# A change to a kernel

A Trainium2 kernel in raw Bass. Each change is traced through the code before it is run; then its result is given, and at the end why.

## The inputs

From the reference program:

~~~python
D_MODEL = 1024
BATCH = 1
SEQ = 256
DEPTH = 2
DEC_BATCH = 8
DEC_SEQ = 1
PAST_LEN = 2048
PAGE_SIZE = 128
MIX_DIM = 2 * D_MODEL
RWKV_DIM = MIX_DIM // 2
RWKV_HEAD = 64
RWKV_HEADS = RWKV_DIM // RWKV_HEAD
DECAY_LORA = 64
AAA_LORA = 64
GATE_LORA = 160
RWKV_PROJ = 3 * RWKV_DIM + DECAY_LORA + AAA_LORA + GATE_LORA
RWKV_GN_EPS = 64e-5
SC_DIM = MIX_DIM // 4
SC_WIDTH = 3
SC_PROJ = 3 * SC_DIM
SSM_DIM = MIX_DIM // 4
SSM_HEADDIM = 64
SSM_HEADS = SSM_DIM // SSM_HEADDIM
SSM_GROUPS = 2
SSM_STATE = 128
SSM_CONV = 4
SSM_CONV_DIM = SSM_DIM + 2 * SSM_GROUPS * SSM_STATE
SSM_PROJ = SSM_DIM + SSM_CONV_DIM + SSM_HEADS
SSD_CHUNK = 128
IN_COLS = RWKV_PROJ + SC_PROJ + SSM_PROJ
D_FF = 2816
NORM_EPS = 1e-6
kernel_name = 'hymba_rwkv7_shortconv_mamba2_macaron_step'
~~~

The reference program's inputs, by name, type and shape:

~~~text
x_prompt: float32 [1, 256, 1024]
x_sample: float32 [8, 1, 1024]
state_rwkv_shift: float32 [2, 8, 3360]
state_rwkv_wkv: float32 [2, 8, 16, 64, 64]
state_sc_buf: float32 [2, 8, 2, 512]
state_ssm_conv: float32 [2, 8, 3, 1024]
state_ssm: float32 [2, 8, 8, 64, 128]
norm_ffn1: float32 [2, 1024]
ffn1_w_in: float32 [2, 1024, 5632]
ffn1_w_out: float32 [2, 2816, 1024]
norm_mix: float32 [2, 1024]
w_in: float32 [2, 1024, 6440]
rwkv_mu: float32 [2, 3360]
rwkv_w0: float32 [2, 1024]
rwkv_w2: float32 [2, 64, 1024]
rwkv_a0: float32 [2, 1024]
rwkv_a2: float32 [2, 64, 1024]
rwkv_g2: float32 [2, 160, 1024]
rwkv_k_k: float32 [2, 1024]
rwkv_k_a: float32 [2, 1024]
rwkv_r_k: float32 [2, 16, 64]
rwkv_ln_w: float32 [2, 1024]
rwkv_ln_b: float32 [2, 1024]
sc_conv_w: float32 [2, 3, 512]
sc_norm: float32 [2, 512]
ssm_conv_w: float32 [2, 4, 1024]
ssm_conv_b: float32 [2, 1024]
ssm_dt_bias: float32 [2, 8]
ssm_A_log: float32 [2, 8]
ssm_D: float32 [2, 8]
ssm_norm: float32 [2, 512]
w_out: float32 [2, 2048, 1024]
norm_ffn2: float32 [2, 1024]
ffn2_w_in: float32 [2, 1024, 5632]
ffn2_w_out: float32 [2, 2816, 1024]
norm_final: float32 [1024]
~~~

## The kernel

This version passes the check below. Parts that the changes do not touch are left out, as marked.

~~~python
from contextlib import ExitStack
import numpy as np
import concourse.bass as bass
from concourse import mybir
F32 = mybir.dt.float32
F32R = mybir.dt.float32r
ALU = mybir.AluOpType
ACT = mybir.ActivationFunctionType
AX = mybir.AxisListType
P = 128
D = 1024
T = 256
NS = 8
N = T + NS
# ... lines 15 to 22 left out
SC = 512
ST = SC // P
SC_PROJ = 3 * SC
SSM_PROJ = 512 + 1024 + 8
IN_COLS = RWKV_PROJ + SC_PROJ + SSM_PROJ
MT = 2 * KT
C = 64
NCH = T // C
NORM_EPS = 1e-6
GN_EPS = 64e-5
DECAY = float(np.exp(-0.5))
LN_SCALE = 2.0 ** 20
LEVELS = (2, 4, 8, 16, 32)
ROWS_A = (("norm_mix", 8), ("norm_ffn2", 8), ("rwkv_mu", 27), ("rwkv_w0", 8), ("rwkv_a0", 8),
          ("rwkv_k_k", 8), ("rwkv_k_a", 8), ("rwkv_r_k", 8), ("rwkv_ln_w", 8), ("rwkv_ln_b", 8))
ROWS_B = (("sc_conv_w", 12), ("sc_norm", 4), ("ssm_conv_w", 32), ("ssm_conv_b", 8), ("ssm_norm", 4))
COL = {}
for _rows, _base in ((ROWS_A, 0), (ROWS_B, P)):
    _at = _base
    for _name, _n in _rows:
        COL[_name] = _at
        _at += _n
NCOLS = P + sum(n for _, n in ROWS_B)
def shape_constants():
    i = np.arange(P)
    same = (i[:, None] // C) == (i[None, :] // C)
    parts = {}
    parts["ident"] = np.eye(P)
    parts["mean"] = np.full((P, P), 1.0 / D)
    parts["head"] = same * 1.0
    j, k = i[:, None] % C, np.arange(C)[None, :]
    parts["cau2"] = np.concatenate([j < k, j <= k], 1) * 1.0
    parts["eye2"] = (j == k) * 1.0
    def level_t(b):
        return (k // (2 * b) == j // (2 * b)) & (k % (2 * b) >= b) & (j % (2 * b) < b)
    parts["first"] = level_t(1) * 1.0
    parts["levels"] = np.concatenate([level_t(b) for b in LEVELS], 1) * 1.0
    t = np.arange(T)
    parts["neg"] = np.concatenate([np.where(t[None, :] >= i[:, None], 0.0, -1e30),
                                   np.where(i[None, :] >= i[:, None], 0.0, -1e30)], 1)
    parts["scan"] = np.tile((np.arange(C + 1) > 0) * 1.0, NCH)[None, :].repeat(P, 0)
    at, where = 0, {}
    for name, a in parts.items():
        where[name] = (at, a.shape[1])
        at += a.shape[1]
    return np.concatenate(list(parts.values()), 1).astype(np.float32), where
CONST_WHERE = shape_constants()[1]
def head_rows(pe, out, ident, m, rows):
    for o in range(2):
        mm = pe.matmul(out[o * HS:(o + 1) * HS], ident[0:8, 2 * m + o:2 * m + o + 1].to_broadcast([8, HS]), rows, start=True, stop=True)
    return mm
class Part:
    def __init__(self, program):
        self.program = program
        self.slot = next(program, None)
    def go(self, slot):
        while self.slot is not None and self.slot <= slot:
            self.slot = next(self.program, None)
    def finish(self):
        while self.slot is not None:
            self.slot = next(self.program, None)
class Stage:
    def __init__(self, nc, tag):
        self.nc, self.tag, self.ctx, self.sems, self.named = nc, tag, ExitStack(), [], {}
    def __enter__(self):
        return self
    def sem(self, name):
        s = self.ctx.enter_context(self.nc.semaphore(f"{self.tag}_{name}"))
        self.sems.append(s)
        return s
    def s(self, name):
        if name not in self.named:
            self.named[name] = self.sem(name)
        return self.named[name]
    def sb(self, name, shape, dt=F32):
        return self.ctx.enter_context(self.nc.sbuf_tensor(f"{self.tag}_{name}", shape, dt))
    def __exit__(self, *exc):
        if exc[0] is None:
            with self.nc.Block() as block:
                @block.gpsimd
                def _(pool):
                    numbers = sorted(s.num for s in self.sems)
                    starts = [n for n in numbers if n - 1 not in numbers]
                    ends = [n + 1 for n in numbers if n + 1 not in numbers]
                    for first, end in zip(starts, ends):
                        pool.sem_clear(range(first, end))
        self.ctx.close()
class Stream:
    RING = 4
    def __init__(self, st, kp, pieces, halves, raw_ring=4, on_dve=None, buffers=None, resident=(), made=None):
        self.pieces, self.halves, self.raw_ring, self.resident = pieces, halves, raw_ring, resident
        self.made, self.skip = made, 0 if made is None else 1
        if buffers is None:
            self.raw = [st.sb(f"raw{i}", [P, kp, 2 * P]) for i in range(raw_ring)]
            self.hi = [st.sb(f"hi{i}", [P, kp, P], F32R) for i in range(self.RING)]
            self.lo = [st.sb(f"lo{i}", [P, kp, P], F32R) for i in range(self.RING)]
        else:
            self.raw, self.hi, self.lo = buffers
        self.loaded = [st.sem(f"raw_loaded{i}") for i in range(raw_ring)]
        self.hi_ready = st.sem("hi_ready")
        self.lo_ready = [st.sem("lo_ready_pool"), st.sem("lo_ready_dve")]
        self.used = st.sem("half_used")
# ... lines 125 to 132 left out
    def load(self, sp, p):
        if p >= self.raw_ring + len(self.resident):
            n = max(self.last[q] for q in range(p - self.raw_ring + 1)) + 1
            sp.wait_ge(self.hi_ready, n - self.skip)
            for eng in range(2):
                if self.on_dve[self.skip:n].count(eng):
                    sp.wait_ge(self.lo_ready[eng], self.on_dve[self.skip:n].count(eng))
# ... lines 140 to 147 left out
    def split_hi(self, act, n):
        if n >= len(self.halves):
            return
        p, _, w, k = self.halves[n]
# ... lines 152 to 156 left out
    def split_lo(self, eng, n):
        if n >= len(self.halves):
            return
        _, _, w, k = self.halves[n]
# ... lines 161 to 163 left out
    def product(self, pe, n, out, x_hi, x_lo, start=True, stop=True, ready=None, part=None):
        _, _, w, k = self.halves[n]
        if n < self.skip:
            hi, lo = self.made
        else:
            pe.wait_ge(self.hi_ready, n + 1 - self.skip)
            pe.wait_ge(self.lo_ready[self.on_dve[n]], self.on_dve[self.skip:n + 1].count(self.on_dve[n]))
# ... lines 171 to 191 left out
class Env:
    def const(self, name):
        at, n = CONST_WHERE[name]
        return self.cst[:, at:at + n]
    def col(self, name, i=0, n=1):
        return self.cols[:, COL[name] + i:COL[name] + i + n]
class Norm(Follower):
    def __init__(self, st, env, tag, gain, bank, h_hi, h_lo, rs, sq, rt, x_ready=None):
        self.env, self.gain, self.bank, self.x_ready = env, gain, bank, x_ready
        self.h_hi, self.h_lo, self.rs, self.sq, self.rt = h_hi, h_lo, rs, sq, rt
        sem = lambda name: st.sem(f"{tag}_{name}")
# ... lines 203 to 223 left out
    def pe_mean(self, pe):
        pe.wait_ge(self.folded, 3)
        pe.matmul(self.env.ps[:, self.bank, 0:N], self.env.const("mean"), self.sq[:, 0], start=True, stop=True).then_inc(self.summed, 1)
    def act_root(self, act):
        act.wait_ge(self.summed, 1)
        act.activation(self.rt[:], self.env.ps[:, self.bank, 0:N], ACT.Sqrt, bias=self.env.eps[:, 0:1]).then_inc(self.rooted, 1)
# ... lines 230 to 238 left out
    def __init__(self, st, env, layer, x_ready=None):
        self.env, self.layer, self.x_ready = env, layer, x_ready
# ... lines 241 to 282 left out
class Ffn:
    def __init__(self, st, env, tag, ws, base, norm, place, bank_free, following=None, side=None, mean_after=1, h_made=False):
        self.env, self.ws, self.base, self.norm, self.bank_free = env, ws, base, norm, bank_free
        self.following, self.side, self.mean_after, self.h_made = following, side, mean_after, h_made
        at = 0
        self.buf = {}
        for name, shape, dt in FFN_BUFFERS:
            self.buf[name] = place(f"{tag}_{name}", at, shape, dt)
            at += 4 * shape[1] * shape[2]
        sem = lambda name: st.sem(f"{tag}_{name}")
# ... lines 293 to 330 left out
        ws, base, buf, env, rs = self.ws, self.base, self.buf, self.env, self.norm.rs
# ... lines 332 to 383 left out
        ws, base, env, norm = self.ws, self.base, self.env, self.norm
# ... lines 385 to 411 left out
class Vectors:
    def __init__(self, st, env, layer, d, place, at):
        self.env = env
# ... lines 415 to 449 left out
    def pe(self, pe):
        env, ps = self.env, self.env.ps
        ident = env.const("ident")
        nb = sum(n for _, n in ROWS_B)
        pe.wait_ge(self.landed, 16 * len(self.loads))
        pe.transpose(ps[:, 4, 0:P], self.rows[:, 0, :], ident)
        pe.transpose(ps[:, 4, P:P + nb], self.rows[0:nb, 1, :], ident[0:nb, 0:nb])
        for m in range(XT):
            pe.transpose(ps[:, 5, m * NS:(m + 1) * NS], self.shift[:, m * P:(m + 1) * P], ident[0:NS, 0:NS])
        for m in range(ST):
            pe.transpose(ps[:, 4, 256 + m * 16:256 + (m + 1) * 16], self.scb[:, m * P:(m + 1) * P], ident[0:16, 0:16])
        for m in range(8):
            pe.transpose(ps[:, 5, 256 + m * 24:256 + (m + 1) * 24], self.conv[:, m * P:(m + 1) * P], ident[0:24, 0:24])
        for m in range(4):
            mm = head_rows(pe, ps[:, 4, 384 + m:384 + m + 1], ident, m, env.heads[:, 2:3])
        mm.then_inc(self.turned, 1)
    def dve(self, dve):
        env, ps = self.env, self.env.ps
        nb = sum(n for _, n in ROWS_B)
# ... lines 469 to 482 left out
def load_stage(nc, env, d):
    with Stage(nc, "load") as st:
# ... lines 485 to 492 left out
        with nc.Block() as block:
            @block.sync
            def _(sp):
                sp.dma_start(env.cst[:, 0:P], d["cst"][:, 0:P]).then_inc(cst_in, 16)
# ... lines 497 to 500 left out
                sp.dma_start(env.cst[:, P:], d["cst"][:, P:]).then_inc(rest_in, 16)
# ... lines 502 to 504 left out
            def _(pool):
# ... lines 506 to 508 left out
            def _(pe):
# ... lines 510 to 512 left out
                pe.transpose(env.ps[:, KT - 1, N:N + n], gains[:], env.const("ident")[0:n, 0:n]).then_inc(gains_turned, 1)
                pe.wait_ge(rows_in, 32)
                for k in range(KT):
                    if k == KT - 1:
                        pe.wait_ge(gains_copied, 1)
                    for a in range(2):
                        pe.transpose(env.ps[:, k, a * P:(a + 1) * P], xp[:, a, k * P:(k + 1) * P], env.const("ident"))
                    pe.transpose(env.ps[:, k, T:N], xs[:, k * P:(k + 1) * P],
                                 env.const("ident")[0:NS, 0:NS]).then_inc(turned, 1)
            @block.scalar
            def _(act):
# ... lines 524 to 528 left out
            def _(dve):
# ... lines 530 to 540 left out
class Final(Follower):
    def __init__(self, st, env, d, x_ready):
        self.env, self.d, self.x_ready = env, d, x_ready
# ... lines 544 to 548 left out
        env = self.env
# ... lines 550 to 555 left out
        env = self.env
# ... lines 557 to 562 left out
    def pe_turn(self, pe, k):
        env, ident = self.env, self.env.const("ident")
        pe.wait_ge(self.gained, k + 1)
        for a in range(2):
            mm = pe.transpose(env.ps[:, 4 + 2 * a + k // 4, k % 4 * P:(k % 4 + 1) * P], env.fin_x[:, k, a * P:(a + 1) * P], ident)
        mm.then_inc(self.turned, 1)
    def pe_side(self, pe, i):
        env, ident = self.env, self.env.const("ident")
# ... lines 571 to 575 left out
        def sample(k):
            mm = pe.transpose(env.ps[0:NS, k // 4, k % 4 * P:(k % 4 + 1) * P], env.fin_x[:, k, T:N], ident)
# ... lines 578 to 585 left out
        mean = env.const("mean")[:, 0:1]
# ... lines 587 to 590 left out
        env = self.env
# ... lines 592 to 599 left out
        env = self.env
# ... lines 601 to 608 left out
        env, y = self.env, self.d["y_prompt"][0].rearrange("(a p) f -> a p f", p=P)
# ... lines 610 to 637 left out
def front_stage(nc, env, mix, layer, d):
    with Stage(nc, f"front{layer}") as st:
        s, ps, at = st.s, env.ps, mix.place
        ident, mean, head = env.const("ident"), env.const("mean"), env.const("head")
        neg = env.const("neg")
        half = (slice(0, HS), slice(HS, P))
        A, B, CB, DB, EB = 3, 4, 5, 6, 7
# ... lines 645 to 651 left out
        for kind, c0, first, count in (("xbc", X0, 0, 8), ("rwkv", 24 * P, 24, 2), ("z", Z0, 0, 4), ("x", SC0 + 1024, 0, 4),
                                       ("c", SC0 + 512, 0, 4), ("b", SC0, 0, 4), ("rwkv", 8 * P, 8, 8), ("rwkv", 0, 0, 8),
                                       ("rwkv", 16 * P, 16, 8)):
            for i in range(0, count, 2):
# ... lines 656 to 676 left out
        tok = at("tok_cum_dt", 72768, [P, 4, 8])
# ... lines 678 to 692 left out
        norm1 = Norm(st, env, "ffn1", lambda k: env.gains[:, layer * KT + k:layer * KT + k + 1], EB, env.in_hi, env.in_lo,
# ... lines 694 to 702 left out
        with nc.Block() as block:
            @block.sync
            def _(sp):
# ... lines 706 to 736 left out
            def _(pool):
# ... lines 738 to 775 left out
            def _(act):
                def gates(p):
# ... lines 778 to 792 left out
                    act.activation(mix.g[:, p], ps[:, EB, 0:N], ACT.Copy).then_inc(s("lora_read"), 1)
                def side(act):
# ... lines 795 to 799 left out
                    for slot in range(2, 12):
# ... lines 801 to 810 left out
                        if slot == 9:
                            act.wait_ge(s("tok_ps"), 1)
                            act.activation(tok[:], ps[:, A, 0:32].rearrange("p (a h) -> p a h", a=4), ACT.Copy).then_inc(s("tok_in"), 1)
# ... lines 814 to 844 left out
                    for m in range(4):
# ... lines 846 to 850 left out
                        for b in range(NS):
                            act.activation(outer[:, b], ps[:, B + b // 4, (b % 4) * P:(b % 4 + 1) * P], ACT.Copy,
                                           scale=xs_dt[:, m, b:b + 1]).then_inc(s("outer_in"), 1)
                        if m == 0:
                            act.wait_ge(s("hfin_ps"), 1)
                            act.activation(btok[:].rearrange("p c g n -> p (c g n)"), ps[:, EB, :], ACT.Copy).then_inc(s("hfin_done"), 1)
                            act.wait_ge(s("hfin_done"), 1)
# ... lines 858 to 921 left out
            def _(dve):
# ... lines 923 to 928 left out
                def shift_samples(m, count):
                    dve.wait_ge(kept, order.index(m + count - 1) + 1)
                    if m == 24:
                        dve.wait_ge(kept, 3)
                    dve.tensor_tensor(mix.xs[:, m:m + count, T:N], mix.xs[:, m:m + count, T:N], env.shift[:, m:m + count],
                                      ALU.add).then_inc(samples, 1)
                def evict(n, kind, m):
                    bank = ps[:, n % 3, 0:N]
                    dve.wait_ge(ws.used, base + n + 1)
                    if kind in ("rwkv", "tail"):
# ... lines 939 to 942 left out
                        if kind == "tail":
                            dve.tensor_tensor(dt[:], bank[32:40], rs[32:40], ALU.mult).then_inc(s("dt_in"), 1)
                        dve.tensor_tensor(prev[0:w, q % 2, 1:1 + N], bank[0:w], rs[0:w], ALU.mult).then_inc(evicted, 1)
# ... lines 946 to 950 left out
                    dve.tensor_tensor(dst, bank, rs[:], ALU.mult).then_inc(evicted, 1)
# ... lines 952 to 969 left out
                def side(dve):
# ... lines 971 to 1003 left out
                    for c in range(2):
                        dve.tensor_tensor(xdt[:, c], ps[:, B + c, :].rearrange("p (h e) -> p h e", h=8),
                                          tok[:, 2 + c].unsqueeze(2).to_broadcast([P, 8, HS]), ALU.mult).then_inc(s("xdt_done"), 1)
                    for j in range(4):
                        yield 14 + 2 * j
                        for h in (2 * j, 2 * j + 1):
# ... lines 1010 to 1013 left out
                            dve.scalar_tensor_tensor(out=seg[:, h % 2, 0:T], in0=ps[:, A, c0:c0 + T], scalar=tok[:, 0, h:h + 1],
                                                     in1=neg[:, 0:T], op0=ALU.subtract, op1=ALU.add).then_inc(s("seg_done"), 1)
                            dve.scalar_tensor_tensor(out=seg[:, h % 2, T:384], in0=ps[:, A, c0 + P:c0 + T], scalar=tok[:, 1, h:h + 1],
                                                     in1=neg[:, T:384], op0=ALU.subtract, op1=ALU.add).then_inc(s("seg_done"), 1)
                            dve.tensor_copy(lastc[:, h:h + 1], ps[:, A, c0 + T - 1:c0 + T]).then_inc(s("row_read"), 1)
                        if j == 3:
                            dve.wait_ge(s("row_read"), 8)
                            dve.tensor_tensor(dend[:], lastc[:].unsqueeze(1).to_broadcast([P, 2, 8]), tok[:, 0:2],
# ... lines 1022 to 1032 left out
                    for m in range(4):
                        dve.scalar_tensor_tensor(out=ym[:, m, 0:T], in0=xa[:, m, 0:T], scalar=env.dcol[:, m:m + 1],
                                                 in1=ps[:, B + m // 2, (m % 2) * T:(m % 2) * T + T], op0=ALU.mult,
# ... lines 1036 to 1075 left out
                    dve.tensor_scalar(sc_root[:], ps[:, EB, 0:N], D / SC, NORM_EPS, ALU.mult, ALU.add).then_inc(s("sc_read"), 1)
# ... lines 1077 to 1088 left out
                    for g in range(2):
                        dve.wait_ge(s("ssm_ms"), g + 1)
                        dve.tensor_scalar(root[:, g], ps[:, B + g, 0:N], D / 256, NORM_EPS, ALU.mult, ALU.add).then_inc(s("ssm_read"), 1)
                    def cumulate(p):
# ... lines 1093 to 1096 left out
                        dve.tensor_tensor_scan(mix.cum[:, p].rearrange("p c t -> p (c t)"), env.const("scan"),
# ... lines 1098 to 1101 left out
                    def weigh_bonus(p):
# ... lines 1103 to 1107 left out
                        dve.scalar_tensor_tensor(out=rk[:, p % 2], in0=r[:, p], scalar=env.col("rwkv_r_k", p), in1=k[:, p],
                                                 op0=ALU.mult, op1=ALU.mult).then_inc(s("rk_done"), 1)
# ... lines 1110 to 1119 left out
                    for slot in range(40, 52):
                        yield slot
                        if slot < 44:
                            for p in (2 * slot - 80, 2 * slot - 79):
                                dve.wait_ge(s("norm_ps"), p + 1)
                                dve.tensor_scalar(nrm[:, p], ps[:, B + p % 2, 0:N], 1e-24, None, ALU.max).then_inc(s("norm_max"), 1)
                        if slot in (45, 47, 50, 51):
                            for p in {45: (0, 1), 47: (2, 3), 50: (4, 5), 51: (6, 7)}[slot]:
                                dve.wait_ge(s("bonus_ps"), p + 1)
                                dve.wait_ge(samples, 4 + p)
                                dve.tensor_tensor(mix.bonus[:, p], v[:, p], ps[:, B + p % 2, 0:N], ALU.mult).then_inc(s("bonus_done"), 1)
# ... lines 1131 to 1170 left out
            def _(pe):
                def row_broadcast(bank, g, bc, h):
                    for q in range(4):
                        c = T + 4 * h + q
                        mm = pe.matmul(ps[:, bank, q * P:(q + 1) * P], xa[:, 4 + 2 * bc + g, c:c + 1].to_broadcast([P, P]), ident,
                                       start=True, stop=True)
                    return mm
                def side(pe):
                    yield 8
                    pe.wait_ge(s("cum_done"), 1)
                    for c in range(2):
                        pe.transpose(ps[:, A, 8 * c:8 * c + 8], cum[:, c * P:(c + 1) * P], ident[0:8, 0:8])
                        mm = pe.transpose(ps[:, A, 16 + 8 * c:24 + 8 * c], dt[:, c * P:(c + 1) * P], ident[0:8, 0:8])
                    mm.then_inc(s("tok_ps"), 1)
                    pe.wait_ge(s("xa_done"), 4)
                    for c in range(2):
                        for m in range(4):
                            mm = pe.transpose(ps[:, B + c, m * P:(m + 1) * P], xa[:, m, c * P:(c + 1) * P], ident)
# ... lines 1189 to 1192 left out
                    for c in range(2):
                        for g in range(2):
                            mm = pe.transpose(ps[:, A, (2 * c + g) * P:(2 * c + g + 1) * P], xa[:, 4 + g, c * P:(c + 1) * P], ident)
# ... lines 1196 to 1200 left out
                    for j in range(5):
# ... lines 1202 to 1206 left out
                            pe.wait_ge(s("seg_done"), 4 * j)
                        for h in (2 * j, 2 * j + 1):
                            if h < 8:
                                mm = pe.matmul(ps[:, A, (h % 2) * T:(h % 2 + 1) * T], ident[0:8, h:h + 1].to_broadcast([8, P]), cum[:],
                                               start=True, stop=True)
                        if j < 4:
                            mm.then_inc(s("row_ps"), 1)
                        yield 14 + 2 * j
                        for h in (2 * j - 2, 2 * j - 1):
                            if h < 0:
                                continue
                            if h == 0:
                                pe.wait_ge(s("xdt_done"), 2)
                            pe.wait_ge(s("score_done"), h + 1)
                            y = ps[half[h % 2], B + h // 4, (h // 2 % 2) * T:(h // 2 % 2) * T + T]
                            pe.matmul(y, xdt[:, 0, h], score[:, h % 2, 0:T], start=True, stop=False, skip_group_check=True)
                            pe.matmul(y[:, P:T], xdt[:, 1, h], score[:, h % 2, T:384], start=False, stop=True,
                                      skip_group_check=True).then_inc(s("y_ps"), 1)
                    yield 23
                    pe.wait_ge(s("das_exp"), 1)
                    pe.wait_ge(s("das_dt"), 1)
                    pe.wait_ge(s("score_done"), 8)
                    for m in range(4):
                        mm = head_rows(pe, ps[:, DB, 16 * m:16 * m + 16], ident, m, das[:])
                    mm.then_inc(s("spread_ps"), 1)
                    for g in range(2):
                        yield 25 + 6 * g
                        if g == 0:
                            pe.wait_ge(s("y_done"), 4)
                            pe.wait_ge(s("xa_smp"), 1)
                        else:
                            pe.wait_ge(s("outer_in"), 2 * NS)
                        for h in range(2):
                            mm = row_broadcast(B + h, g, 0, h)
                        mm.then_inc(s("bc_ps"), 1)
                        yield 26 + 6 * g
                        if g == 0:
                            pe.wait_ge(s("xde_done"), 2)
                            for m in range(4):
                                for c in range(2):
                                    mm = pe.matmul(ps[:, EB, m * P:(m + 1) * P], xdt[:, c, 2 * m:2 * m + 2].rearrange("p h e -> p (h e)"),
                                                   btok[:, c, m // 2], start=c == 0, stop=c == 1)
                            mm.then_inc(s("hfin_ps"), 1)
                            pe.wait_ge(s("row_read"), 8)
                            pe.wait_ge(s("spread_in"), 1)
                        else:
                            pe.wait_ge(s("smp_c"), 4)
                        for h in range(2):
                            mm = row_broadcast(DB if h else A, g, 1, h)
                        mm.then_inc(s("bc_ps"), 1)
                    yield 35
                    pe.wait_ge(s("sc_sq"), 1)
                    pe.wait_ge(s("hfin_done"), 1)
                    for i in range(ST):
                        mm = pe.matmul(ps[:, EB, 0:N], mean, sq[:, i], start=i == 0, stop=i == ST - 1)
                    mm.then_inc(s("sc_ms"), 1)
                    yield 37
                    pe.wait_ge(s("new_in"), 7)
                    pe.wait_ge(s("smp_c"), 8)
                    pe.wait_ge(s("sc_read"), 1)
                    for i in range(ST):
                        pe.transpose(ps[0:18, A, i * P:(i + 1) * P], scn[:, i], ident)
                    for i in range(8):
                        mm = pe.transpose(ps[0:27, DB + i // 4, (i % 4) * P:(i % 4 + 1) * P], cvn[:, i], ident)
                    mm.then_inc(s("new_ps"), 1)
                    yield 38
                    pe.wait_ge(s("ssm_sq"), 1)
                    pe.wait_ge(s("outer_in"), 4 * NS)
                    for g in range(2):
                        for i in range(2):
                            mm = pe.matmul(ps[:, B + g, 0:N], mean, sq[:, 2 * g + i], start=i == 0, stop=i == 1)
                        mm.then_inc(s("ssm_ms"), 1)
                    for slot in range(39, 51):
                        yield slot
                        if slot < 45 or 47 <= slot < 49:
                            p = slot - 39 if slot < 45 else slot - 41
                            c = slice(p * P, (p + 1) * P)
                            if p == 0:
                                pe.wait_ge(s("rows_done"), 3)
                                pe.wait_ge(s("lora_in"), 64)
                                pe.wait_ge(s("lr_done"), 3)
                            else:
                                pe.wait_ge(s("lora_read"), 3 * p)
                            pe.matmul(ps[:, A, 0:N], wa2[0:64, c], mix.xs[0:64, 24], start=True, stop=True).then_inc(s("lora_ps"), 1)
                            pe.matmul(ps[:, DB, 0:N], wa2[64:P, c], mix.xs[64:P, 24], start=True, stop=True).then_inc(s("lora_ps"), 1)
                            pe.matmul(ps[:, EB, 0:N], g2[:, c], mix.xs[:, 25], start=True, stop=False)
                            pe.matmul(ps[:, EB, 0:N], g2b[:, c], mix.xs[0:32, 26], start=False, stop=True).then_inc(s("lora_ps"), 1)
                        if slot < 43:
                            for p in (2 * slot - 78, 2 * slot - 77):
                                pe.wait_ge(s("kk_sq"), p // 4 + 1)
                                if p == 0:
                                    pe.wait_ge(s("ssm_read"), 2)
                                if p >= 2:
                                    pe.wait_ge(s("norm_max"), p - 1)
                                pe.matmul(ps[:, B + p % 2, 0:N], head, nrm[:, p], start=True, stop=True).then_inc(s("norm_ps"), 1)
                        for p in {44: (0, 1), 46: (2, 3), 49: (4, 5), 50: (6, 7)}.get(slot, ()):
                            pe.wait_ge(s("rk_done"), p + 1)
                            if p == 0:
                                pe.wait_ge(s("norm_max"), RT)
                            if p >= 2:
                                pe.wait_ge(s("bonus_done"), p - 1)
                            pe.matmul(ps[:, B + p % 2, 0:N], head, rk[:, p % 2], start=True, stop=True).then_inc(s("bonus_ps"), 1)
                ffn.pe(pe)
                more = Part(side(pe))
                for n in range(H):
                    if n >= 3:
                        pe.wait_ge(evicted, n - 2)
                    else:
                        pe.wait_ge(ffn.x_added, n + 5)
                    if n == 3:
                        pe.wait_ge(s("dt_in"), 1)
                    ws.product(pe, base + n, ps[0:halves[base + n][2], n % 3, 0:N], h_hi, h_lo,
                               ready=norm2.pe_ready(pe) if n == 0 else None)
                    if n == 1:
                        norm2.pe_mean(pe)
                    more.go(n)
                more.finish()
class Mix:
    pass
def mix_stages(nc, env, layer, d):
    mix = Mix()
    with ExitStack() as ctx:
        aligned = lambda a: (a + 31) // 32 * 32
        xs_at, ys_at, mix.xs, mix.ys = env.xs_at, env.ys_at, env.xs, env.ys
        def rounded(name, address, first):
            return nc.alloc_sbuf_tensor_at(f"{name}_{layer}", [P, RT, N], F32R, offset=address + 4 * N * first)
        mix.short_hi, mix.short_lo = rounded("short_hi", xs_at, 8), rounded("short_lo", ys_at, 0)
        mix.y_hi, mix.y_lo = rounded("y_hi", xs_at, 16), rounded("y_lo", xs_at, 0)
        with ExitStack() as zone:
            base = aligned(nc.sbuf_base)
            zone.enter_context(nc.sbuf_tensor(f"zone_{layer}", [P, ZONE // 4], F32))
            def place(name, offset, shape, dt=F32):
                return nc.alloc_sbuf_tensor_at(f"{name}_{layer}", shape, dt, offset=base + offset)
            mix.place = place
            mix.kkn = place("kk_normed", 12288, [P, RT, N])
            mix.cum = place("cum_decay", 29184, [P, RT, NCH, C + 1])
            mix.sws = place("decay_gate_sample", 37504, [P, RT, NS])
            mix.nb = place("minus_b", 37760, [P, RT, N])
            mix.g = place("gate", 46208, [P, RT, N])
            mix.bonus = place("bonus", 54656, [P, RT, N])
            mix.last = place("last_rows", 77696, [P, XT, 9])
            mix.pq0, mix.bk0 = place("first_decays", 8192, [P, 2, NCH, C + 1]), place("first_b_k", 70720, [P, 2, T])
            mix.ar0, mix.vecs = place("first_a_r", 74592, [P, 2, T]), place("sample_vecs", 72768, [P, RT, 5, NS])
            mix.root, mix.sc_root = place("ssm_root", 68608, [P, 2, N]), place("sc_root", 76640, [P, N])
            front_stage(nc, env, mix, layer, d)
            back_stage(nc, env, mix, layer, d)
def back_stage(nc, env, mix, layer, d):
    LV, V = len(LEVELS), 5
    KK, DEC, MB, KEY, REC = range(V)
    with Stage(nc, f"back{layer}") as st:
        s, ps, at = st.s, env.ps, mix.place
        base2 = (nc.sbuf_base + 31) // 32 * 32
        def over(name, offset, shape, dt=F32):
            return nc.alloc_sbuf_tensor_at(f"{name}_{layer}", shape, dt, offset=base2 + offset)
# ... lines 1361 to 1364 left out
        tok = st.sb("tok", [P, 3, 3, 2, P])
        gm = st.sb("products", [P, 3, 4, 4, C])
# ... lines 1367 to 1388 left out
        ident, cau, eye2 = env.const("ident"), env.const("cau2"), env.const("eye2")
        first, levels = env.const("first"), env.const("levels")
# ... lines 1391 to 1401 left out
        T1B, UB, GB, WB, EB = 0, 1, 3, 5, 6
        head, dev = env.const("head"), r
# ... lines 1404 to 1427 left out
        with nc.Block() as block:
            @block.sync
            def _(sp):
# ... lines 1431 to 1468 left out
            def _(pool):
                def weigh(p):
                    b4 = p % 4
                    pool.wait_ge(s("pq_done"), 2 * p)
                    if p >= 4:
                        pool.wait_ge(s("transfer_in"), 2 * (p - 3))
# ... lines 1475 to 1483 left out
                def level(p, i):
# ... lines 1485 to 1487 left out
                    pool.tensor_tensor(lev[:, n % 2], gm[:, p % 3, :, 0],
# ... lines 1489 to 1500 left out
                for g in range(RT + 1):
# ... lines 1502 to 1504 left out
                    if g < RT:
# ... lines 1506 to 1508 left out
                        pool.tensor_tensor(xt[:, g % 3], gm[:, g % 3, :, 0], first[:].unsqueeze(1).to_broadcast([P, 4, C]),
# ... lines 1510 to 1534 left out
            def _(act):
# ... lines 1536 to 1540 left out
                def tokens(p, part):
                    act.wait_ge(s("tok_ps"), 2 * p + part + 1)
                    if part == 0:
                        act.activation(tok[:, p % 3, 0:2].rearrange("p a c f -> p (a c f)"), ps[:, GB, :], ACT.Copy).then_inc(s("tok_in"), 1)
                    else:
                        act.activation(tok[:, p % 3, 2].rearrange("p c f -> p (c f)"), ps[:, GB + 1, 0:T], ACT.Copy).then_inc(s("tok_in"), 1)
# ... lines 1547 to 1563 left out
                def state_copy(p, c):
                    n = 4 * p + c
                    act.wait_ge(s("st_ps"), n + 1)
                    act.activation(state_at[:, c], ps[:, EB + c % 2, G0 + c // 2 * C:G0 + c // 2 * C + C], ACT.Copy,
                                   scale=cend[:, p, c:c + 1]).then_inc(s("st_in"), 1)
                def y_copy(p):
                    act.wait_ge(s("y_ps"), p + 1)
                    act.activation(r[:, p, 0:T].rearrange("p (c o t) -> p c o t", c=2, o=2),
                                   ps[:, EB:EB + 2, Y0:Y0 + P].rearrange("p o (c t) -> p c o t", c=2), ACT.Copy).then_inc(s("y_in"), 1)
                def final_copy(p):
# ... lines 1574 to 1576 left out
                    act.activation(fin[:, p % 2], ps[0:C, EB, 0:P], ACT.Copy).then_inc(s("fin_in"), 1)
# ... lines 1578 to 1726 left out
            def _(dve):
                def mask(p, h):
                    dve.wait_ge(s("g_ps"), p + 1)
                    dve.tensor_tensor(gm[:, p % 3, 2 * h:2 * h + 2].rearrange("p c (a k) t -> p (c a) (k t)", a=2),
# ... lines 1731 to 1749 left out
                def transfer(p):
                    by_chunk = lambda a: a.rearrange("p (c o) t -> p o c t", o=2)
                    banks = lambda c0: ps[:, EB:EB + 2, c0:c0 + P].rearrange("p o (c t) -> p o c t", c=2)
                    dve.wait_ge(s("transfer_ps"), p + 1)
                    dve.tensor_tensor(by_chunk(carry[:]), banks(M0), eye2.unsqueeze(1).unsqueeze(1).to_broadcast([P, 2, 2, C]),
                                      ALU.add).then_inc(s("transfer_in"), 1)
                    dve.tensor_tensor(by_chunk(read[:]), banks(R0), by_chunk(a_r(p)[:, 1].rearrange("p (c t) -> p c t", t=C)),
                                      ALU.add).then_inc(s("transfer_in"), 1)
# ... lines 1758 to 1880 left out
            def _(pe):
                def turn(p, part):
                    pe.wait_ge(s("masked"), 2 * p + 1 + part)
                    src = [b_k(p)[:, 0], b_k(p)[:, 1]] if part == 0 else [v[:, p], a_r(p)[:, 0]]
                    for i, x0 in enumerate(src):
                        for cp in range(2):
                            at = (2 * i + cp) * P
                            mm = pe.transpose(ps[:, GB + part, at:at + P], x0[:, cp * P:(cp + 1) * P], ident)
                    mm.then_inc(s("tok_ps"), 1)
                def gram(p):
# ... lines 1891 to 1893 left out
                    for cp in range(2):
                        for a in range(2):
                            at = (2 * cp + a) * 2 * C
                            for o in range(2):
                                c = slice((2 * cp + o) * C, (2 * cp + o + 1) * C)
# ... lines 1899 to 1924 left out
                    blocks(T1B, lev[:, n % 2], x[:, p % 2]).then_inc(s("t1_ps"), 1)
                def level_u(p, i):
                    n = LV * p + i
                    pe.wait_ge(s("t1_in"), n + 1)
                    if n:
                        pe.wait_ge(s("xt_up"), n)
                    if i < LV - 1:
                        blocks(UB, xt[:, p % 3], t1[:]).then_inc(s("u_ps"), 1)
                    blocks(UB + 1, t1[:], xt[:, p % 3]).then_inc(s("ut_ps"), 1)
                def gv(p):
                    if p == 0:
                        pe.wait_ge(s("shift_rows_done"), 1)
                    pe.wait_ge(s("masked"), 2 * p + 2)
                    pe.wait_ge(s("tok_in"), 3 * p + 2)
                    if p:
                        pe.wait_ge(s("uw_in"), p)
                    if p >= 2:
                        pe.wait_ge(s("var_in"), p - 1)
                    for q in range(4):
                        for w in half:
                            mm = pe.matmul(ps[w, WB, q * C:(q + 1) * C], gm[w, p % 3, q, 2], tok[w, p % 3, 2, q % 2, half[q // 2]],
                                           start=True, stop=True)
                    mm.then_inc(s("rv_ps"), 1)
                def solve(p):
                    pe.wait_ge(s("xt_up"), LV * (p + 1))
                    pe.wait_ge(s("rv_in"), p + 1)
                    pe.wait_ge(s("tok_in"), 3 * p + 3)
                    for q in range(4):
                        for w in half:
                            mm = pe.matmul(ps[w, WB, q * P:(q + 1) * P], xt[w, p % 3, q],
                                           rw[w, p % 2, q].rearrange("p a f -> p (a f)"), start=True, stop=True)
                    mm.then_inc(s("uw_ps"), 1)
                def blocks_of():
                    for cp in range(2):
                        for o in range(2):
                            for h in range(2):
                                yield cp, o, half[o], 2 * h + cp, half[h]
                def transfer(p):
                    pe.wait_ge(s("uw_in"), p + 1)
                    if p == 0:
                        pe.wait_ge(s("shift_rows_done"), 7)
                    if p:
                        pe.wait_ge(s("y_in"), p)
                        pe.wait_ge(s("fin_in"), p)
                    for cp, o, w, q, f in blocks_of():
                        at = M0 + cp * C
                        pe.matmul(ps[f, EB + o, at:at + C], uw[w, q, 1], tok[w, p % 3, 0, cp, f], start=True, stop=True)
                    for cp, o, w, q, f in blocks_of():
                        at = R0 + cp * C
                        mm = pe.matmul(ps[f, EB + o, at:at + C], uw[w, q, 1], gm[w, p % 3, q, 1], start=True, stop=True)
                    mm.then_inc(s("transfer_ps"), 1)
                def own_outputs(p):
                    pe.wait_ge(s("transfer_in"), 2 * p + 2)
                    for cp, o, w, q, f in blocks_of():
                        at = Y0 + cp * C
                        pe.matmul(ps[f, EB + o, at:at + C], tok[w, p % 3, 2, cp, f], gm[w, p % 3, q, 3], start=cp == 0, stop=False,
                                  skip_group_check=True)
                    for cp, o, w, q, f in blocks_of():
                        at = Y0 + cp * C
                        pe.matmul(ps[f, EB + o, at:at + C], uw[w, q, 0], gm[w, p % 3, q, 1], start=False, stop=cp + o == 0,
                                  skip_group_check=True)
                def own_states(p):
                    for cp, o, w, q, f in blocks_of():
                        at = G0 + cp * C
                        pe.matmul(ps[f, EB + o, at:at + C], tok[w, p % 3, 1, cp, f], tok[w, p % 3, 2, cp, f], start=False,
                                  stop=False, skip_group_check=True)
                    for cp, o, w, q, f in blocks_of():
                        at = G0 + cp * C
                        mm = pe.matmul(ps[f, EB + o, at:at + C], tok[w, p % 3, 0, cp, f], uw[w, q, 0], start=False,
                                       stop=cp + o == 0, skip_group_check=True)
                    mm.then_inc(s("st_ps"), 1)
                def chunk(p, c):
                    bank, at = EB + c % 2, c // 2 * C
                    pe.wait_ge(s("st_in"), 4 * p + c)
                    for f in half:
                        mm = pe.matmul(ps[f, bank, Y0 + at:Y0 + at + C], state_at[f, c - 1], read[f, c], start=False, stop=True,
                                       skip_group_check=True)
                    if c == NCH - 1:
                        mm.then_inc(s("y_ps"), 1)
                    for f in half:
                        mm = pe.matmul(ps[f, bank, G0 + at:G0 + at + C], carry[f, c], state_at[f, c - 1], start=False, stop=True,
                                       skip_group_check=True)
                    mm.then_inc(s("st_ps"), 1)
                def turn_final(p):
                    pe.wait_ge(s("st_in"), 4 * (p + 1))
                    pe.wait_ge(s("y_in"), p + 1)
                    pe.transpose(ps[0:C, EB, 0:P], state_at[:, NCH - 1], ident).then_inc(s("fin_ps"), 1)
                def mean_of(p):
                    pe.wait_ge(s("y_in"), p + 1)
                    pe.wait_ge(s("step"), STEPS * (p + 1))
                    pe.wait_ge(s("uw_in"), min(p + 2, RT))
                    if p:
                        pe.wait_ge(s("var_in"), p)
                    pe.matmul(ps[:, WB, 0:N], head, r[:, p], start=True, stop=True).then_inc(s("mean_ps"), 1)
                def variance_of(p):
                    pe.wait_ge(s("dev_sq"), p + 1)
                    pe.matmul(ps[:, WB, 0:N], head, v[:, p], start=True, stop=True).then_inc(s("var_ps"), 1)
                def short(mt, part=None):
                    if mt == 0:
                        pe.wait_ge(s("short_hi"), 4)
                        pe.wait_ge(s("short_lo"), 4)
                        pe.wait_ge(s("tok_in"), 3 * RT)
                    if mt == 2:
                        pe.wait_ge(s("t1_in"), LV * RT)
                        pe.wait_ge(s("xt_up"), LV * RT)
                    if mt == 5:
                        pe.wait_ge(s("y_in"), RT)
                    if mt == 6:
                        pe.wait_ge(s("fin_in"), RT)
                    if mt == 7:
                        pe.wait_ge(s("var_ln"), 3)
                    ws.product(pe, mt, ps[:, OUT_BANK[mt], 0:N], short_hi, short_lo, start=True, stop=False, part=part)
                def shift_turn(i):
                    if i >= 3:
                        pe.wait_ge(s("shift_rows_done"), max(j for j in range(i) if SHIFT_BANK[j] == SHIFT_BANK[i]) + 1)
                    for j in range(4 * i, min(4 * i + 4, XT)):
                        mm = pe.transpose(ps[0:9, SHIFT_BANK[i], (j % 4) * P:(j % 4 + 1) * P], last[:, j], ident)
                    mm.then_inc(s("shift_ps"), 1)
                for m in range(RT):
                    mm = pe.transpose(ps[0:V * NS, UB + m // 4, m % 4 * P:m % 4 * P + P],
                                      vecs[:, m].rearrange("p v b -> p (v b)"), ident)
                mm.then_inc(s("vecs_ps"), 1)
                for g in range(RT + 2):
                    l, c, p = g - 1, g - 2, g - 3
                    if g < RT:
                        gram(g)
                    if g == 0:
                        shift_turn(0)
                        shift_turn(1)
                        shift_turn(2)
                    if 0 <= l < RT:
                        level_t1(l, 0)
                    if g == 1:
                        shift_turn(3)
                        shift_turn(4)
                    if c >= 0:
                        solve(c)
                    if g == 1:
                        pe.wait_ge(s("turned"), 2)
                    if 0 <= l < RT:
                        level_u(l, 0)
                    if c >= 1:
                        turn_final(c - 1)
                    if g == RT:
                        short(0)
                        short(1)
                    if g == RT + 1:
                        short(2)
                    if 0 <= l < RT:
                        level_t1(l, 1)
                    if c >= 0:
                        transfer(c)
                    if 0 <= l < RT:
                        level_u(l, 1)
                    if g < RT:
                        turn(g, 0)
                    if p >= 0:
                        mean_of(p)
                    if g == RT + 1:
                        short(3)
                    if 0 <= l < RT:
                        level_t1(l, 2)
                    if c >= 0:
                        own_outputs(c)
                    if 0 <= l < RT:
                        level_u(l, 2)
                    if c >= 0:
                        own_states(c)
                    if g == 1:
                        shift_turn(5)
                        shift_turn(6)
                    if 0 <= l < RT:
                        level_t1(l, 3)
                    if g < RT:
                        turn(g, 1)
                    if p >= 0:
                        variance_of(p)
                    if 0 <= l < RT:
                        level_u(l, 3)
                    if c >= 0:
                        chunk(c, 1)
                    if 0 <= l < RT:
                        level_t1(l, 4)
                        gv(l)
                    if g == RT + 1:
                        short(4, range(0, 3))
                    if c >= 0:
                        chunk(c, 2)
                    if g == RT + 1:
                        short(4, range(3, 6))
                    if 0 <= l < RT:
                        level_u(l, 4)
                    if g < RT:
                        turn_x(g)
                    if c >= 0:
                        chunk(c, 3)
                short(4, range(6, 8))
                mean_of(RT - 1)
                short(5)
                variance_of(RT - 1)
                turn_final(RT - 1)
                short(6)
                short(7)
                def ready(j):
                    pe.wait_ge(s("y_hi"), j + 1)
                    pe.wait_ge(s("y_lo"), j + 1)
                for mt in range(KT):
                    ws.product(pe, KT + mt, ps[:, OUT_BANK[mt], 0:N], y_hi, y_lo, start=False, stop=True,
                               ready=ready if mt == 0 else None)
                ffn.pe(pe)
OUTS = {
    "y_prompt": (1, T, D), "y_sample": (NS, 1, D),
    "p_shift": (DEPTH, 1, RWKV_PROJ), "p_wkv": (DEPTH, 1, 16, HS, HS), "p_sc": (DEPTH, 1, 2, SC),
    "p_conv": (DEPTH, 1, 3, D), "p_ssm": (DEPTH, 1, 8, HS, P),
    "s_shift": (DEPTH, NS, RWKV_PROJ), "s_wkv": (DEPTH, NS, 16, HS, HS), "s_sc": (DEPTH, NS, 2, SC),
    "s_conv": (DEPTH, NS, 3, D), "s_ssm": (DEPTH, NS, 8, HS, P),
}
def trunk(nc, d):
    with ExitStack() as ctx:
        def sb(name, shape, dt=F32):
            return ctx.enter_context(nc.sbuf_tensor(name, shape, dt))
        env = Env()
        env.cst = sb("cst", [P, sum(n for _, n in CONST_WHERE.values())])
        env.x = sb("x", [P, KT, N])
        env.eps = sb("eps", [P, 3])
        env.cols = sb("cols", [P, NCOLS])
        env.omu = sb("one_minus_mu", [P, XT])
        env.oka = sb("one_minus_ka", [P, RT])
        env.shift = sb("shift_state", [P, XT, NS])
        env.scb = sb("sc_state", [P, ST, 2 * NS])
        env.conv = sb("conv_state", [P, 8, 3 * NS])
        env.heads = sb("ssm_heads", [8, 5])
        env.dcol = sb("ssm_d", [P, 4])
        env.gains = sb("gains", [P, (DEPTH + 1) * KT])
        env.ps = ctx.enter_context(nc.psum_tensor("ps", [P, 8, 512], F32))
        env.xs_at = (nc.sbuf_base + 31) // 32 * 32
        env.xs = sb("xs", [P, XT, N])
        env.ys_at = (nc.sbuf_base + 31) // 32 * 32
        env.ys = sb("y_short", [P, MT - RT, N])
        carried = lambda name, at, cols, dt: nc.alloc_sbuf_tensor_at(name, [P, KT, cols], dt, offset=at)
        env.in_hi, env.in_lo = carried("in_h_hi", env.xs_at, N, F32R), carried("in_h_lo", env.xs_at + 4 * KT * N, N, F32R)
        env.first_hi = nc.alloc_sbuf_tensor_at("first_hi", [P, KT, P], F32R, offset=(nc.sbuf_base + 31) // 32 * 32 + ZONE + 72960)
        env.first_lo = carried("first_lo", env.xs_at + 8 * KT * N + 1056, 2 * P, F32R)
        env.fin_x, env.fin_sq = carried("fin_x", env.xs_at, N, F32), carried("fin_squares", env.xs_at + 4 * KT * N, N, F32)
        flat = lambda name, at, shape: nc.alloc_sbuf_tensor_at(name, shape, F32, offset=at)
        env.fin_sum = flat("fin_squares_sum", env.xs_at + 8 * KT * N, [P, N])
        env.fin_rows, env.fin_sample_rows = flat("fin_rows", env.xs_at + 8 * KT * N + 1056, [P, 2, D]), flat("fin_sample_rows", env.ys_at, [NS, D])
        env.fin_rs, env.fin_rt = flat("fin_rs", env.ys_at + 4 * D, [P, 4]), flat("fin_root", env.ys_at + 4 * D + 32, [P, 4])
        env.first_raw = [carried("first_raw0", env.xs_at + 8 * KT * N + 1056, 2 * P, F32), carried("first_raw1", env.ys_at, 2 * P, F32)]
# ... lines 2174 to 2177 left out
def kernel(**inputs):
# ... lines 2179 to 2186 left out
    cst = shape_constants()[0]
    arrays["in_cst"] = cst
    d["cst"] = nc.dram_tensor("in_cst", cst.shape, F32, kind="ExternalInput").ap()
# ... lines 2190 to 2194 left out
~~~

## The check

Each version is built for the chip and then run in the instruction-level simulator with its race detector on. The run must end, and the outputs must be finite and agree with the reference within bounds. A version can fail by a data race, a semaphore race, a deadlock, NaN or inf, wrong values, a read of memory that it has not written, or a refusal by the build. The simulator fills memory that was never written with NaN and refuses most reads of bytes that still belong to an earlier tile. The race detector takes semaphore waits and drains, with what follows from them, as order. Queue order serves between TensorE's matmuls and transposes, except in the row-tile case below; on another engine it does not order a compute instruction's write after an earlier compute instruction's read, whatever the distance. It also counts as data races, when nothing orders them, two engines on one PSUM bank and 32-partition quadrant, reads included; two matmuls from different row tiles of one tiling mode into one bank and quadrant; and two Pool instructions in which different Q7 cores both read or both write the same 16 partitions, the cores being counted from each operand's start partition. A wait on an engine's compute instruction covers its earlier compute instructions. Most reads of SBUF or PSUM bytes last written under another tensor's name are refused, padding included.

## Change 1, to the kernel above

~~~diff
--- before.py
+++ after.py
@@ -1974,19 +1974,19 @@
                         mm = pe.matmul(ps[f, EB + o, at:at + C], uw[w, q, 1], gm[w, p % 3, q, 1], start=True, stop=True)
                     mm.then_inc(s("transfer_ps"), 1)
                 def own_outputs(p):
-                    pe.wait_ge(s("transfer_in"), 2 * p + 2)
                     for cp, o, w, q, f in blocks_of():
                         at = Y0 + cp * C
-                        pe.matmul(ps[f, EB + o, at:at + C], tok[w, p % 3, 2, cp, f], gm[w, p % 3, q, 3], start=cp == 0, stop=False,
+                        pe.matmul(ps[f, EB + o, at:at + C], tok[w, p % 3, 2, cp, f], gm[w, p % 3, q, 3], start=False, stop=False,
                                   skip_group_check=True)
                     for cp, o, w, q, f in blocks_of():
                         at = Y0 + cp * C
                         pe.matmul(ps[f, EB + o, at:at + C], uw[w, q, 0], gm[w, p % 3, q, 1], start=False, stop=cp + o == 0,
                                   skip_group_check=True)
                 def own_states(p):
+                    pe.wait_ge(s("transfer_in"), 2 * p + 2)
                     for cp, o, w, q, f in blocks_of():
                         at = G0 + cp * C
-                        pe.matmul(ps[f, EB + o, at:at + C], tok[w, p % 3, 1, cp, f], tok[w, p % 3, 2, cp, f], start=False,
+                        pe.matmul(ps[f, EB + o, at:at + C], tok[w, p % 3, 1, cp, f], tok[w, p % 3, 2, cp, f], start=cp == 0,
                                   stop=False, skip_group_check=True)
                     for cp, o, w, q, f in blocks_of():
                         at = G0 + cp * C
@@ -2085,11 +2085,11 @@
                     if 0 <= l < RT:
                         level_t1(l, 2)
                     if c >= 0:
-                        own_outputs(c)
+                        own_states(c)
                     if 0 <= l < RT:
                         level_u(l, 2)
                     if c >= 0:
-                        own_states(c)
+                        own_outputs(c)
                     if g == 1:
                         shift_turn(5)
                         shift_turn(6)
~~~

### Trace

1. The diff, hunk by hunk.
- Hunk 1a: `own_outputs` loses `pe.wait_ge(s("transfer_in"), 2 * p + 2)`; its first loop (banks `EB`, `EB + 1` = 6, 7, columns `Y0 + cp * C`) goes from `start=cp == 0` to `start=False`.
- Hunk 1b: `own_states` gains that wait; its first loop (same banks, columns `G0 + cp * C`) goes from `start=False` to `start=cp == 0`.
- Hunk 2: in the `g` loop the calls swap: `own_states(c)`, `level_u(l, 2)`, `own_outputs(c)`. The `st_ps` increment at the end of `own_states` now comes before the `own_outputs` matmuls.

2. The `transfer_in` wait. The vector engine's `transfer(p)` reads `banks(M0)` and `banks(R0)` in banks 6 and 7 and increments `transfer_in` twice. Thresholds: p = 0 gives 2, p = 3 gives 8, p = 7 gives 16, unchanged. `own_states` now comes first and carries the wait, so every matmul of both functions issues after it. No cycle arises: the vector side needs only `transfer_ps`, which the PE raises earlier in the same trip.

3. The written-bits. `blocks_of` yields (cp, o, h) = (0,0,0), (0,0,1), (0,1,0), (0,1,1), then the same with cp = 1. With cp = 0 each (bank 6 + o, half h) gets exactly one `start=True` matmul, of 64 partitions, two quadrants. The Trainium skill, PSUM — Partial Sum Buffer, states that such a matmul clears the bits of the whole bank on the quadrants it writes, and that later ones overwrite where the bit is clear and add where it is set. So G0 with cp = 0 overwrites, G0 + 64 overwrites on clear bits, and the second loop adds. Then `own_outputs` finds Y0 and Y0 + 64 clear, overwrites, and adds in its second loop. `level_u(l, 2)` in between writes banks `UB`, `UB + 1` = 1, 2. The sums are as before.

4. The moved `st_ps` increment. The count per p is one from `own_states` and three from `chunk(p, 1..3)`, four in all, in the same order. The reader is
`act.wait_ge(s("st_ps"), n + 1)` with `n = 4 * p + c`, then a copy from `ps[:, EB + c % 2, G0 + c // 2 * C: ...]`.
For c = 0 this reads bank 6, all 128 partitions, after `st_ps` reaches 1 (p = 0), 13 (p = 3), 29 (p = 7). Those values come from `own_states(p)`.

5. What writes bank 6 after that increment? Before the change `own_states` held the last matmuls into banks 6 and 7 before `chunk(c, 1)`, and `chunk` opens with `pe.wait_ge(s("st_in"), 4 * p + c)`, which is 1 for p = 0, c = 1. Now `own_outputs(p)` follows the increment, and its o = 0 matmuls write `ps[f, EB, Y0 + cp * C: ...]` over both halves, so all four quadrants. It has no wait of its own left.

6. Does `level_u(l, 2)` order them? At g = 2, c = 0, l = 1: n = 5 · 1 + 2 = 7, waits `t1_in` ≥ 8 and `xt_up` ≥ 7. The lines that raise these, and the order of the scalar engine's calls, are left out. `t1_in` ≥ 8 follows `t1_ps` from `level_t1(1, 2)`, issued before `own_states(0)`; no printed line ties it to `st_in`. At g = 9 (RT = 8, c = 7, l = 8) `0 <= l < RT` is false, `level_u` is skipped, and `own_outputs(7)` follows `own_states(7)` with no wait at all between them. There `state_copy(7, 0)` is released by `st_ps` ≥ 29, and the PE first waits for it at `chunk(7, 1)`, `st_in` ≥ 29, after the writes. The scalar read of bank 6 and the tensor writes to bank 6 are unordered.

7. Do different columns save it? G0 and Y0 are different ranges, but the same page of the Trainium skill says two engines on one bank and quadrant collide even on disjoint columns, and the check counts this as a data race. The suspicion stands.

8. Remaining places. `y_copy` waits on `y_ps` from `chunk(p, 3)`, which issues after `own_outputs`; matmuls complete in program order, so Y is complete. The operands `tok`, `gm`, `uw` are now read by `own_outputs` after the `st_ps` increment; the waits of the next writer of `uw` are left out. `chunk(p, 1)` in bank 7 follows `own_outputs` in queue order. No new name, shape or space appears.

9. Weighing. The accumulation flags and semaphore counts are consistent, so no refusal, deadlock or wrong value is expected first. The bank 6 conflict between `state_copy(p, 0)` and `own_outputs(p)` is possible from p = 0 and certain for p = 7, where no wait intervenes. The forecast is a data race on PSUM.

Verdict before the run: it fails with a data race (chance of passing: 4 in 100).

### Result

The version failed with a data race.

~~~text
PsumBankConflict: PSUM bank conflict (core 0): PE WRITE(ps) and the earlier Activation READ(ps) both use PSUM bank 6, partitions 0-31, and nothing orders them: the earlier instruction is Activation instruction #450 and engine PE is only synchronized with Activation instructions through #449.
Prior Instruction I-6748 : ACT Activation wait:S[back0_st_ps]>=1 out=[dt.float32@back0_states_set:[[256, 128], [1, 64]]] in=[dt.float32@ps_set+3328:[[4096, 128], [1, 64]], 0, dt.float32@back0_chunk_decay_set:[[32, 128], [1, 1]], 0] func=ActivationFunctionType.Copy  update:S[back0_st_in]++1
Current Instruction I-8892 :  PE Matmult out=[dt.float32@ps_set+3456:[[4096, 64], [1, 64]]] in=[dt.float32@back0_products_set+192:[[3072, 64], [1, 64]], dt.float32@back0_tok_set+512:[[2304, 64], [1, 64]]] start_tensor_calc=False stop_tensor_calc=False tile_size=(64, 64) tile_position=(0, 0) 
~~~

## Trying a fix

Steps 4 to 7 found it: Activation #450 is `state_copy(0, 0)`, released by `st_ps` at 1; I-8892 is an `own_outputs(0)` write into bank 6. A repair must raise `st_ps` after those writes, which also keeps `chunk(p, 1)` ordered behind them across row tiles.

~~~diff
--- before.py
+++ after.py
@@ -1981,6 +1981,7 @@
                     for cp, o, w, q, f in blocks_of():
                         at = Y0 + cp * C
-                        pe.matmul(ps[f, EB + o, at:at + C], uw[w, q, 0], gm[w, p % 3, q, 1], start=False, stop=cp + o == 0,
-                                  skip_group_check=True)
+                        mm = pe.matmul(ps[f, EB + o, at:at + C], uw[w, q, 0], gm[w, p % 3, q, 1], start=False, stop=cp + o == 0,
+                                       skip_group_check=True)
+                    mm.then_inc(s("st_ps"), 1)
                 def own_states(p):
                     pe.wait_ge(s("transfer_in"), 2 * p + 2)
@@ -1991,7 +1992,6 @@
                     for cp, o, w, q, f in blocks_of():
                         at = G0 + cp * C
-                        mm = pe.matmul(ps[f, EB + o, at:at + C], tok[w, p % 3, 0, cp, f], uw[w, q, 0], start=False,
-                                       stop=cp + o == 0, skip_group_check=True)
-                    mm.then_inc(s("st_ps"), 1)
+                        pe.matmul(ps[f, EB + o, at:at + C], tok[w, p % 3, 0, cp, f], uw[w, q, 0], start=False,
+                                  stop=cp + o == 0, skip_group_check=True)
                 def chunk(p, c):
                     bank, at = EB + c % 2, c // 2 * C
~~~

The increment now follows both functions' matmuls, so `state_copy(p, 0)` starts after them and `st_in` orders `chunk(p, 1)` behind them. A mere `st_in` wait in `own_outputs` would leave its row tile 64 writes to bank 7 unordered with the chunk's row tile 0. The count stays four per p, no wait is added, and the increment keeps its old place after `level_u(l, 2)`. Operand reads are covered again; only a left-out dependence on the swapped order remains as a risk. Chance of passing: 95 in 100.

The patched version passed the check.

The pass bears out steps 3 and 4: flags and counts hold in the new order, though it was not run on a chip. The patch cures the fault but gives up the early release of `state_copy(p, 0)`. The cause's "must raise `st_ps`" is too strong: waits on `st_in` and on `own_outputs` completing would also serve. The row-tile risk named with the patch is plain for p = 7; earlier, `level_u(l, 3)` likely orders the writes.

## Why change 1 failed

The rule is in the message and in the Trainium skill, PSUM — Partial Sum Buffer: two engines may not use one bank and quadrant unordered, even on disjoint columns. Before the change `own_outputs(p)` issued ahead of the matmul that raised `st_ps`, and the later writes of `chunk` wait on `st_in`. By that page a chip is harmed when the accesses overlap: a collision error and mostly wrong read data.

The trace in hindsight. The forecast was right. Steps 4 and 5 decided it, and step 7 supplied the bank rule. Step 6 rested on left-out lines for the order of the scalar engine's calls and for what raises `t1_in`. The result settles its open doubt: the waits of `level_u(1, 2)` do not cover `state_copy(0, 0)`, so the conflict that step 9 held possible at p = 0 is reported there. Step 3's flags are borne out by the patched version, which keeps them.

Step 8 leans on queue order for `chunk(p, 1)` in bank 7. That does not serve there: in `own_outputs` the o = 1 matmuls use row tile 64 and write both halves, while the chunk's first half uses row tile 0. For p = 7 no printed wait puts the chunk behind them in the failing version, a second conflict of the same origin. The patched version closes it, since `st_in` there follows them. Step 8's doubt about the next writer of `uw` stays open, because in the patched version the increment again follows those reads.

To carry over. When two groups of matmuls into one PSUM bank are swapped, find the increment that releases another engine's read of that bank and check that every matmul into the same bank and quadrant issued after it, whatever columns it writes, waits for that read or is itself waited for before that read. Check too that matmuls from different row tiles of one tiling mode into one bank and quadrant do not rest on queue order.
